# A change to a kernel

A Trainium2 kernel in raw Bass. Each change is traced through the code before it is run; then its result is given, and at the end why.

## The inputs

From the reference program:

~~~python
D_MODEL = 1024
BATCH = 1
SEQ = 128
DEPTH = 2
DEC_BATCH = 1
DEC_SEQ = 512
PAST_LEN = 128
GRID_W = 64
POS_BASE = 10000.0
N_EVEN = (DEPTH + 1) // 2
N_ODD = DEPTH // 2
N_DIR = 2
A_HEADS = 12
A_HEAD_DIM = 64
D_A = A_HEADS * A_HEAD_DIM
DECAY_LORA = 64
AAA_LORA = 64
GATE_LORA = 128
B_GROUPS = 4
B_GROUP_DIM = 64
D_B = B_GROUPS * B_GROUP_DIM
D_C = 512
CONV_WIDTH = 31
D_HEADS = 4
D_HEAD_DIM = 128
D_D = D_HEADS * D_HEAD_DIM
CHUNK = 128
N_EXPERTS = 16
D_EXPERT = 1024
EC_FACTOR = 2
RMS_EPS = 1e-6
LN_EPS = 1e-5
GN_EPS = 64e-5
kernel_name = 'hybrid_rwkv7_fnet_conformer_gmlp_ec_moe_diffusion_step'
~~~

The reference program's inputs, by name, type and shape:

~~~text
x_prompt: float32 [1, 128, 1024]
x_sample: float32 [1, 512, 1024]
state_wkv: float32 [1, 1, 2, 12, 64, 64]
c: float32 [1, 1024]
c_ctx: float32 [1024]
mod_w: float32 [2, 1024, 6144]
mod_b: float32 [2, 6144]
norm_mix: float32 [2, 1024]
norm_ffn: float32 [2, 1024]
final_norm: float32 [1024]
ev_w_in: float32 [1, 1024, 2560]
ev_w_out: float32 [1, 1024, 1024]
ev_mu_rkv: float32 [1, 3, 768]
ev_mu_wag: float32 [1, 3, 1024]
ev_w0: float32 [1, 2, 768]
ev_w1: float32 [1, 2, 1024, 64]
ev_w2: float32 [1, 2, 64, 768]
ev_a0: float32 [1, 2, 768]
ev_a1: float32 [1, 2, 1024, 64]
ev_a2: float32 [1, 2, 64, 768]
ev_g1: float32 [1, 1024, 128]
ev_g2: float32 [1, 128, 768]
ev_k_k: float32 [1, 768]
ev_k_a: float32 [1, 768]
ev_r_k: float32 [1, 12, 64]
ev_gn_w: float32 [1, 768]
ev_gn_b: float32 [1, 768]
od_w_in: float32 [1, 1024, 2048]
od_w_out: float32 [1, 1024, 1024]
od_conv_w: float32 [1, 31, 512]
od_conv_b: float32 [1, 512]
od_cln_g: float32 [1, 512]
od_cln_b: float32 [1, 512]
od_vln_g: float32 [1, 512]
od_vln_b: float32 [1, 512]
od_w_s: float32 [1, 4, 128, 128]
od_b_s: float32 [1, 4, 128]
moe_router: float32 [2, 1024, 16]
moe_router_b: float32 [2, 16]
moe_w_gate: float32 [2, 16, 1024, 1024]
moe_w_up: float32 [2, 16, 1024, 1024]
moe_w_down: float32 [2, 16, 1024, 1024]
~~~

## The kernel

This version passes the check below. Parts that the changes do not touch are left out, as marked.

~~~python
from contextlib import ExitStack, contextmanager
import numpy as np
import concourse.bass as bass
from concourse import mybir
ALU = mybir.AluOpType
ACT = mybir.ActivationFunctionType
AX = mybir.AxisListType
F32 = mybir.dt.float32
F32R = mybir.dt.float32r
U8 = mybir.dt.uint8
U32 = mybir.dt.uint32
P = 128
D = 1024
KC = D // P
NS, NP = 512, 128
T = NS + NP
NT = T // P
# ... lines 18 to 20 left out
HD = 64
# ... lines 22 to 26 left out
EXPH = float(np.exp(-0.5))
# ... lines 28 to 43 left out
NHPV = 12
# ... lines 45 to 49 left out
def build(nc, t):
    ctx = ExitStack()
    with ctx:
        def sb(name, shape, dt=F32):
            return ctx.enter_context(nc.sbuf_tensor(name, shape, dt))
        lasting, passing = {}, {}
        scope = []
        def sem(name):
            if name.startswith(("slab", "act_done", "dve_done", "pool_done", "sp_done", "pe_done", "swdma")):
                if name not in lasting:
                    lasting[name] = ctx.enter_context(nc.semaphore(name))
                return lasting[name]
            if name not in passing:
                passing[name] = scope[-1].enter_context(nc.semaphore(name))
            return passing[name]
# ... lines 65 to 80 left out
        ones = sb("ones", [P, P])
        eps = sb("eps", [P, 3])
# ... lines 83 to 87 left out
        def pair(q):
            return psf[:, q * 1024:q * 1024 + T]
# ... lines 90 to 148 left out
        def route_add(pe, i, w, src, seg, start=False, stop=False):
# ... lines 150 to 217 left out
        act_done, dve_done, pool_done, sp_done = (sem(e + "_done") for e in ("act", "dve", "pool", "sp"))
        @contextmanager
        def mixer_memory(layer):
            with ExitStack() as mem:
                mix = mem.enter_context(nc.sbuf_tensor(f"mix_{layer}", [P, KC, T], F32))
                lora = mem.enter_context(nc.sbuf_tensor(f"lora_{layer}", [P, 3, T], F32))
# ... lines 224 to 226 left out
                area = mem.enter_context(nc.sbuf_tensor(f"wk_{layer}", [P, size], F32))
# ... lines 228 to 237 left out
        def expert_memory(layer):
            with ExitStack() as mem:
                def tile(name, shape, dt=F32):
                    work[name] = mem.enter_context(nc.sbuf_tensor(f"{name}_{layer}", shape, dt))
# ... lines 242 to 323 left out
        def load_pair0(sp):
            win, w2 = first_weights()
# ... lines 326 to 361 left out
        def take_mods(dve, a, b, bank=6):
            dve.wait_ge(sem("mod_done"), 1).then_inc(sem("mod_done"), -1)
            out = mod[:, :, :, :, :].rearrange("p l s j r -> p (l s) j r")[:, a:b]
            bias = V("mod_b").rearrange("p (s j) -> p s j", j=KC)[:, a:b]
# ... lines 366 to 371 left out
        def take_gain(dve, l, n):
            part, g = ((1, "norm_mix"), (4, "norm_ffn"))[n]
            dve.scalar_tensor_tensor(gain[:, 2 * l + n], mod[:, l, part], 1.0,
                                        bcast(V(g, 8 * l, 8 * l + 8), 2, 2), ALU.add, ALU.mult).then_inc(dve_done, 1)
            dve.wait_ge(dve_done, 1).then_inc(dve_done, -1)
        def opening():
            mix, lora = work["mix"], work["lora"]
# ... lines 379 to 394 left out
            halves = ((0, NS), (NS, T))
            SUMS = 2
            with stage() as block:
# ... lines 398 to 423 left out
                def _(pool):
                    pool.memset(mean1024[:, :], 1.0 / D).then_inc(pool_done, 1)
                    pool.memset(mean512[:, :], 1.0 / 512).then_inc(pool_done, 1)
                    pool.memset(ones[:, :], 1.0).then_inc(pool_done, 1)
                    for n, v in enumerate((RMS_EPS, LN_EPS, GN_EPS)):
                        pool.memset(eps[:, n:n + 1], v).then_inc(pool_done, 1)
# ... lines 430 to 434 left out
                    col = C("poscol").rearrange("p (c w) -> p c w", c=4)
                    for c in range(KC):
                        g = x[:, c, 0:NS].rearrange("p (r w) -> p r w", w=64)
                        pos = bcast(row[:, c], 2, 64) if c < 4 else bcast(col[:, c - 4], 1, 8)
                        pool.tensor_tensor(g, g, pos, ALU.add).then_inc(pool_done, 1)
# ... lines 440 to 446 left out
                def _(pe):
# ... lines 448 to 468 left out
                    def low_rank(c):
                        for s in range(3):
                            pe.wait_ge(sem("xm_ready"), 1).then_inc(sem("xm_ready"), -1)
                            for a, b in halves:
                                last = pe.matmul(pair(s)[:, a:b], w1[:, c, s], xm[c % 2][:, s, a:b], start=c == 0, stop=c == KC - 1)
                            if c == KC - 1:
                                last.then_inc(sem("lora_ready"), 1)
                        if c < KC - 2:
                            last.then_inc(sem("xm_used"), 1)
# ... lines 478 to 511 left out
                def _(act):
                    def done(*names):
                        act.wait_ge(act_done, 1).then_inc(act_done, -1)
                        for name in names:
                            act.sem_inc(sem(name), 1)
                    act.wait_ge(sem("vec_in"), 16).then_inc(sem("vec_in"), -16)
                    act.activation(th, V("cond").rearrange("p (c r) -> p c r", r=2), ACT.Tanh, scale=0.5).then_inc(act_done, 1)
# ... lines 519 to 525 left out
                    for c in range(KC):
                        act.wait_ge(sem("scaled"), 1).then_inc(sem("scaled"), -1)
                        act.activation(h[:, c, 0:NS], h[:, c, 0:NS], ACT.Identity, scale=gain[:, 0, c, 0:1], bias=mod[:, 0, 0, c, 0:1]).then_inc(act_done, 1)
                        done("h_sample", "h_mixed")
                    act.wait_ge(sem("u_ready"), 1).then_inc(sem("u_ready"), -1)
                    for m in range(2):
                        act.activation(ufeat[:, m], pair(1 + m), ACT.Copy).then_inc(act_done, 1)
                    act.wait_ge(act_done, 2).then_inc(act_done, -2)
                    act.sem_inc(sem("u_sbuf"), 1)
                    for tt in range(NT):
                        act.wait_ge(sem("utok_ready"), 1).then_inc(sem("utok_ready"), -1)
                        act.activation(utok[:, tt].rearrange("p m k n -> p (m k n)"), ps[:, tt % 2], ACT.Copy).then_inc(sem("utok_copied"), 1)
                    for m in range(2):
                        act.wait_ge(sem("fourier_ready"), 1).then_inc(sem("fourier_ready"), -1)
                        act.activation(mix[:, HP + m], pair(1 + m), ACT.Copy).then_inc(sem("fourier_read"), 1)
                    for s in range(3):
                        act.wait_ge(sem("lora_ready"), 1).then_inc(sem("lora_ready"), -1)
                        act.activation(lora[:, s], pair(s), ACT.Copy if s == 1 else ACT.Tanh, scale=(1.0, 1.0, 0.5)[s]).then_inc(act_done, 1)
                        done(*(("half_sigmoid",) if s == 2 else ()))
                @block.vector
                def _(dve):
                    def done(n=1):
                        dve.wait_ge(dve_done, n).then_inc(dve_done, -n)
                    def prompt(c):
                        dve.wait_ge(sem("scaled_d"), 1).then_inc(sem("scaled_d"), -1)
                        dve.tensor_scalar(h[:, c, NS:T], h[:, c, NS:T], gain[:, 0, c, 1:2], mod[:, 0, 0, c, 1:2], ALU.mult, ALU.add).then_inc(dve_done, 1)
                        done()
                        dve.sem_inc(sem("h_prompt"), 1)
                    def mixed(c):
                        d, hc = dh[:, c % 2], h[:, c]
                        dve.wait_ge(sem("h_mixed"), 1).then_inc(sem("h_mixed"), -1)
                        dve.tensor_tensor(d[:, 1:T - 1], hc[:, 0:T - 2], hc[:, 2:T], ALU.add).then_inc(dve_done, 1)
# ... lines 558 to 561 left out
                        dve.scalar_tensor_tensor(d, d, 0.5, hc, ALU.mult, ALU.subtract).then_inc(dve_done, 1)
# ... lines 563 to 565 left out
                        mu = V("mu_wag").rearrange("p (s c) -> p s c", s=3)
                        for s in range(3):
                            dve.scalar_tensor_tensor(xm[c % 2][:, s], d, mu[:, s, c:c + 1], hc, ALU.mult, ALU.add).then_inc(sem("xm_ready"), 1)
# ... lines 569 to 572 left out
                    dve.scalar_tensor_tensor(th, th, 1.0, cond, ALU.add, ALU.mult).then_inc(dve_done, 1)
# ... lines 574 to 590 left out
                    dve.tensor_scalar(lora[:, 2], lora[:, 2], 0.5, 0.5, ALU.mult, ALU.add).then_inc(dve_done, 1)
# ... lines 592 to 604 left out
        def even_heads():
            mix, lora, wk = work["mix"], work["lora"], work["area"]
            ca = Carve()
            mat = ca(NT, 2, 2, 4, P)
            xx = ca(NT, 2, 2, 2, HD)
            yw = ca(NT, 2, 2, HD)
            us = Carve(ca.at - NT * 4 * HD)(2, NT, P)
            assert ca.at == PAIR0[0]
            win = ca(KC, 3, P)
# ... lines 614 to 620 stand in the diff
            kp = ca(2, NT, P)
            tokm = ca(NT, 4, P)
            vtok = ca(NT, P)
            s0 = ca(2, NT, P)
            rs = ca(4, P)
            bon = ca(T)
            lw0 = ca(T)
            rel = ca(2, NT, P + 1)
            eP = ca(2, NT, P + 1)
            eN = rel
            ec = ca(2, NT)
            ctr = ca(NT)
            stin = ca(2, HD)
            sout = ca(2, HD)
            stmp = ca(2, P)
            ecc = ca(2, NT)
# ... lines 637 to 644 stand in the diff
            lv = work["m8"]
            invT = lambda g, z, hh, lo, hi: xx[lo:hi, g, z, 0, hh]
            inv = lambda g, z, hh, lo, hi: xx[lo:hi, g, 1 - z, 1, hh]
# ... lines 648 to 655 left out
            halves = ((0, NS), (NS, T))
            Q, K, VV = 0, 1, 2
# ... lines 658 to 665 left out
            with stage() as block:
                @block.sync
                def _(sp):
# ... lines 669 to 671 left out
                    def load_vectors(i):
                        sp.dma_start(hpv, t["hpv"][bass.ds(i, 1)].rearrange("a p n -> p (a n)")).then_inc(sem("hpv_in"), 16)
                    def load_weights(i):
                        for s in (K, Q, VV):
                            sp.dma_start(win[:, :, s], wv[bass.ds(i, 1), s].rearrange("a p c n -> p (a c) n")).then_inc(sem("win_in"), 16)
                        sp.dma_start(w2, w2v[bass.ds(i, 1), :, 0:2].rearrange("a p s n -> p (a s) n")).then_inc(sem("win_in"), 16)
# ... lines 678 to 714 left out
                def _(pe):
                    HALF = ((0, HD), (HD, P))
                    def slot_read(n=1):
                        pe.wait_ge(sem("e_read"), n).then_inc(sem("e_read"), -n)
                    def project(s, q, chunks):
                        for c in chunks:
                            for a, b in halves:
                                last = pe.matmul(pair(q)[:, a:b], win[:, c, s], h[:, c, a:b], start=c == 0, stop=c == KC - 1)
                        if chunks[-1] == KC - 1:
                            last.then_inc(sem("e_ready"), 1)
                    def low_ranks(s, places):
                        for a, b in halves:
                            for z, q in enumerate(places):
# ... lines 728 to 733 stand in the diff
                            last = pe.matmul(pair(q)[:, a:b], headones, kk[:, a:b], start=True, stop=True)
                        last.then_inc(sem("e_ready"), 1)
                    def bonus():
                        pe.wait_ge(sem("bonus_in"), 1).then_inc(sem("bonus_in"), -1)
                        for a, b in halves:
                            last = pe.matmul(pair(1)[:, a:b], headones, shf[:, 0, a:b], start=True, stop=True)
                        last.then_inc(sem("bonus_sum"), 1)
# ... lines 741 to 751 stand in the diff
                        9: (lambda: project(VV, 0, (6,)),),
                        10: (lambda: project(VV, 0, (7,)),),
                    }
# ... lines 755 to 757 left out
                    def y_variance():
                        pe.wait_ge(sem("ysq_ready"), 1).then_inc(sem("ysq_ready"), -1)
                        for a, b in halves:
                            last = pe.matmul(pair(1)[:, a:b], headones, ysq[:, a:b], start=True, stop=True)
# ... lines 762 to 770 left out
                    def heads(following):
                        n = 0
                        for tt in range(NT):
                            if tt in QUERY_ENDS[:-1]:
                                pe.wait_ge(sem("feat_ready"), 1).then_inc(sem("feat_ready"), -1)
                            for z in range(2):
# ... lines 777 to 780 left out
                                for k, src in enumerate((nb, kp)):
                                    for hh in range(2):
                                        lo, hi = hh * HD, hh * HD + HD
                                        last = pe.matmul(ps[:, 4 + (n + 2 + hh) % 4, k * 256:(k + 1) * 256], src[lo:hi, z, tt], ar[lo:hi, z, tt], start=True, stop=True)
# ... lines 785 to 790 left out
                            for z in range(2):
                                pe.transpose(ps[:, tt % 2, z * P:(z + 1) * P], nb[:, z, tt], ident)
# ... lines 793 to 980 left out
                        for a, b in halves:
                            last = pe.matmul(pair(0)[:, a:b], wg, lora[:, 2, a:b], start=True, stop=True)
                        last.then_inc(sem("gate_ready"), 1)
                        pe.wait_ge(sem("y_sbuf"), 1).then_inc(sem("y_sbuf"), -1)
                        for a, b in halves:
                            last = pe.matmul(pair(2)[:, a:b], headones, ysb[:, a:b], start=True, stop=True)
                        last.then_inc(sem("ymean_ready"), 1)
                        if not following:
# ... lines 989 to 999 left out
                    project(K, 0, range(KC))
                    low_ranks(0, (1, 2))
                    slabs(18, 19)
                    slot_read(2)
                    low_ranks(1, (0, 1))
                    slabs(19, 20)
                    slot_read()
                    knorm(2)
                    slot_read()
                    project(Q, 0, range(KC))
                    slabs(20, 21)
                    slot_read()
                    project(VV, 1, range(KC))
                    slabs(21, 2 * PARTS)
                    slot_read(3)
# ... lines 1015 to 1019 left out
                def _(act):
                    def done(*names):
                        act.wait_ge(act_done, 1).then_inc(act_done, -1)
                        for name in names:
                            act.sem_inc(sem(name), 1)
                    def copy_raw(s, q, *names, parts=None):
                        if parts:
                            act.wait_ge(sem("keys_ready"), parts).then_inc(sem("keys_ready"), -parts)
# ... lines 1028 to 1053 stand in the diff
                        act.wait_ge(sem("k_ready"), 1).then_inc(sem("k_ready"), -1)
                        act.activation(kk, rkv[:, K], ACT.Square, scale=hv[:, HPV["k_k"]:HPV["k_k"] + 1]).then_inc(act_done, 1)
                        done("sq_ready")
                    def k_root(q):
                        act.wait_ge(sem("e_ready"), 1).then_inc(sem("e_ready"), -1)
                        act.activation(kk, pair(q), ACT.Sqrt).then_inc(act_done, 1)
                        done("e_read", "knorm_root")
                    def copy_r(j, bank):
                        act.wait_ge(sem("r_ready"), 1).then_inc(sem("r_ready"), -1)
                        n = len(steps[j])
                        act.activation(rs[:, 0:n], ps[:, bank, 0:n * P].rearrange("p (u n) -> p u n", u=n), ACT.Copy).then_inc(act_done, 1)
                        done("r_copied")
                    def copy_gate(*names):
                        act.wait_ge(sem("gate_ready"), 1).then_inc(sem("gate_ready"), -1)
                        act.activation(gate, pair(0), ACT.Copy).then_inc(act_done, 1)
                        done("gate_copied", "wg_free", *names)
                    def copy_bonus():
                        act.wait_ge(sem("bonus_sum"), 1).then_inc(sem("bonus_sum"), -1)
                        act.activation(shf[:, 0], pair(1), ACT.Copy).then_inc(act_done, 1)
                        done("bonus_read", "bonus_copied")
                    def y_root():
                        act.wait_ge(sem("yvar_ready"), 1).then_inc(sem("yvar_ready"), -1)
                        act.activation(root, pair(1), ACT.Sqrt, scale=1.0 / HD, bias=eps[:, 2:3]).then_inc(act_done, 1)
                        done("yroot_ready")
                    def heads(following):
                        for tt in range(NT):
                            act.wait_ge(sem("tok_ready"), 1).then_inc(sem("tok_ready"), -1)
                            act.activation(tokm[:, tt].rearrange("p u n -> p (u n)"), ps[:, tt % 2], ACT.Copy).then_inc(act_done, 1)
                            done("tok_copied")
                            if tt == 3:
                                act.wait_ge(sem("vtok_ready"), 1).then_inc(sem("vtok_ready"), -1)
                                act.activation(vtok.rearrange("p t n -> p (t n)"), pair(1), ACT.Copy).then_inc(act_done, 1)
                                done("vtok_copied")
                        y_root()
                        act.sem_inc(sem("yvar_read"), 1)
                        copy_r(0, 1)
                        for u in range(NZ):
# ... lines 1091 to 1096 stand in the diff
                                    copy_raw(K, 0, parts=NT)
                        for first, end, bank in CORNERS:
                            n = end - first
                            act.wait_ge(sem("corner_ready"), 1).then_inc(sem("corner_ready"), -1)
                            act.activation(mat[0:HD, first:end, 0, :, 0, HD:P], ps[0:HD, bank, 0:n * P].rearrange("p (t h n) -> p t h n", t=n, h=2), ACT.Copy).then_inc(act_done, 1)
                            act.activation(mat[HD:P, first:end, 1, :, 0, 0:HD], ps[HD:P, bank, 0:n * P].rearrange("p (t h n) -> p t h n", t=n, h=2), ACT.Copy).then_inc(act_done, 1)
                            act.wait_ge(act_done, 1).then_inc(act_done, -1)
# ... lines 1104 to 1109 stand in the diff
                            if following and j == ST - 1:
                                act.sem_inc(sem("states_read"), 1)
# ... lines 1112 to 1119 stand in the diff
                                act.activation(us[:, :, ST], ps[:, 7, 2 * P:4 * P].rearrange("p (u n) -> p u n", u=2), ACT.Copy).then_inc(act_done, 1)
                                act.wait_ge(act_done, 1).then_inc(act_done, -1)
                            done("u_copied")
                            if following:
                                if j == 0:
                                    decay_tanh(1, q=1)
# ... lines 1126 to 1138 stand in the diff
                        if following:
                            copy_gate("gate_read")
                            copy_bonus()
# ... lines 1142 to 1144 left out
                        act.activation(ysq, yc, ACT.Square).then_inc(act_done, 1)
                        done("ysq_ready")
                        if not following:
# ... lines 1148 to 1153 stand in the diff
                    k_squares()
                    rel_done()
                    exps(0)
                    k_root(2)
# ... lines 1158 to 1165 stand in the diff
                    copy_bonus()
                    act.activation(ysq, rkv[:, VV], ACT.Square).then_inc(act_done, 1)
                    done("ysq_ready")
# ... lines 1169 to 1172 left out
                def _(pool):
# ... lines 1174 to 1177 left out
                    with pool.Fori(0, HP) as i:
                        for s in (K, Q, VV):
                            src, out = proj[:, place[s]], shf[:, place[s]]
                            pool.wait_ge(sem("raw_ready"), 1).then_inc(sem("raw_ready"), -1)
                            pool.tensor_tensor(out[:, 1:T - 1], src[:, 0:T - 2], src[:, 2:T], ALU.add).then_inc(pool_done, 1)
                            pool.wait_ge(pool_done, 1).then_inc(pool_done, -1)
                            pool.tensor_copy(out[:, 0:NS + 1:NS], src[:, 1:NS + 2:NS]).then_inc(pool_done, 1)
                            pool.tensor_copy(out[:, NS - 1:T:NP], src[:, NS - 2:T - 1:NP]).then_inc(pool_done, 1)
# ... lines 1186 to 1192 left out
                        pool.tensor_tensor(mat[:, :, 0, :, 3], mat[:, :, 0, :, 3], mat[:, :, 1, :, 3], ALU.add).then_inc(pool_done, 1)
# ... lines 1194 to 1196 left out
                def _(dve):
                    def done(n=1):
                        dve.wait_ge(dve_done, n).then_inc(dve_done, -n)
                    def col(name, k=0):
                        n = HPV[name] + k
                        return hv[:, n:n + 1]
# ... lines 1203 to 1219 stand in the diff
                        dve.tensor_tensor(rel[:, z, :, 1:P + 1], rel[:, z, :, 1:P + 1], bcast(ctr, 2, P), ALU.subtract).then_inc(dve_done, 1)
                        dve.tensor_scalar(rel[:, z, :, 0], ctr, -1.0, None, ALU.mult).then_inc(dve_done, 1)
# ... lines 1222 to 1232 stand in the diff
                            dve.sem_inc(sem("k_shifted"), 1)
                        if s == Q:
                            dve.sem_inc(sem("r_shifted"), 1)
                    def normed_k():
                        dve.wait_ge(sem("knorm_root"), 1).then_inc(sem("knorm_root"), -1)
                        dve.tensor_scalar(kk, kk, 1e-12, None, ALU.max).then_inc(dve_done, 1)
                        done()
                        dve.reciprocal(kk, kk).then_inc(dve_done, 1)
                        done()
                        dve.scalar_tensor_tensor(kk, rkv[:, K], col("k_k"), kk, ALU.mult, ALU.mult).then_inc(dve_done, 1)
                        done()
                    inc, exc = slice(1, P + 1), slice(0, P)
                    fb = (eN[:, 0, :, inc], eP[:, 1, :, exc])
                    fr = (eP[:, 0, :, inc], eN[:, 1, :, exc])
                    fa = (eP[:, 0, :, exc], eN[:, 1, :, inc])
                    def tiles(ap):
                        return ap.rearrange("p (t n) -> p t n", t=NT)
# ... lines 1250 to 1258 stand in the diff
                        dve.wait_ge(sem("exp_ready"), 1).then_inc(sem("exp_ready"), -1)
                        dve.tensor_tensor(kp[:, z], tiles(kn), fb[z], ALU.mult).then_inc(dve_done, 1)
                        dve.tensor_copy(ec[:, z], eN[:, z, :, 0]).then_inc(dve_done, 1)
# ... lines 1262 to 1276 stand in the diff
                        for z in range(2):
                            dve.tensor_tensor(ar[:, z, :, 0], tiles(kk), fa[z], ALU.mult).then_inc(dve_done, 1)
                        done(2)
                    def queries(k, following):
                        a, b = QUERY_ENDS[k], QUERY_ENDS[k + 1]
                        if following:
                            dve.wait_ge(sem("ar_read"), 1).then_inc(sem("ar_read"), -1)
                        for z in range(2):
                            dve.tensor_tensor(ar[:, z, a:b, 1], tiles(rkv[:, Q])[:, a:b], fr[z][:, a:b], ALU.mult).then_inc(dve_done, 1)
                        done(2)
                        dve.sem_inc(sem("feat_ready"), 1)
                        if k == len(QUERY_ENDS) - 2:
                            dve.sem_inc(sem("invT_free"), 2 if following else 1)
                    def y_centred():
                        dve.wait_ge(sem("ymean_ready"), 1).then_inc(sem("ymean_ready"), -1)
                        dve.scalar_tensor_tensor(yc, pair(2), -1.0 / HD, ysb, ALU.mult, ALU.add).then_inc(dve_done, 1)
                        done()
                        dve.sem_inc(sem("yc_ready"), 1)
                    def y_rate(k):
                        if k == 0:
                            dve.wait_ge(sem("yroot_ready"), 1).then_inc(sem("yroot_ready"), -1)
                        dve.reciprocal(root[:, k * 160:(k + 1) * 160], root[:, k * 160:(k + 1) * 160]).then_inc(dve_done, 1)
                        done()
                    def y_scaled():
                        dve.tensor_tensor(yc, yc, root, ALU.mult).then_inc(dve_done, 1)
                        done()
                    def y_shifted():
                        dve.tensor_scalar(yc, yc, gnv[:, 0:1], gnv[:, 1:2], ALU.mult, ALU.add).then_inc(dve_done, 1)
                        done()
                        dve.tensor_tensor(yc, yc, bon, ALU.add).then_inc(dve_done, 1)
                        done()
                    def y_gated(slot):
                        dve.wait_ge(sem("gate_copied"), 1).then_inc(sem("gate_copied"), -1)
                        dve.tensor_tensor(mix[:, slot].rearrange("p a n -> p (a n)"), yc, gate, ALU.mult).then_inc(dve_done, 1)
                        done()
                    def bonus():
                        dve.wait_ge(sem("bonus_copied"), 1).then_inc(sem("bonus_copied"), -1)
                        dve.tensor_tensor(bon, shf[:, 0], rkv[:, VV], ALU.mult).then_inc(dve_done, 1)
                        dve.tensor_copy(gnv, hv[:, HPV["gn_w"]:HPV["gn_w"] + 2]).then_inc(dve_done, 1)
# ... lines 1316 to 1339 left out
                    def heads(i, following):
# ... lines 1341 to 1369 left out
                        def advance(j):
# ... lines 1371 to 1373 left out
                            dve.tensor_tensor(stmp[:, 0:2], ps[:, 4, 0:2 * P].rearrange("p (u n) -> p u n", u=2), cells_of(s0f, j), ALU.add).then_inc(dve_done, 1)
# ... lines 1375 to 1379 left out
                            if j == 0:
# ... lines 1381 to 1383 left out
                                        dve.tensor_scalar(sout[lo:hi, z], ps[lo:hi, 4, (2 + z) * P + lo:(2 + z) * P + hi], ec[lo:hi, z, ST:ST + 1], None, ALU.mult).then_inc(dve_done, 1)
                                done(4)
                                dve.sem_inc(sem("sout_ready"), 1)
# ... lines 1387 to 1401 stand in the diff
                            norm_features(0)
                            norm_features(1)
                            shift(Q)
                            key_queries(True)
# ... lines 1406 to 1415 stand in the diff
                            y_scaled()
                            y_shifted()
                            y_gated(slice(0, 1))
                    dve.wait_ge(sem("s0_zero"), 1).then_inc(sem("s0_zero"), -1)
                    vectors()
                    shift(K)
                    decay(0)
                    decay(1, (lw0, bon))
                    key_features(0)
                    key_features(1)
# ... lines 1426 to 1428 left out
                    shift(Q)
                    key_queries(False)
                    for k in range(2):
# ... lines 1432 to 1437 stand in the diff
                        take_gain(dve, l, n)
                    for i in range(HP - 1):
                        heads(i, True)
                    heads(HP - 1, False)
        def out_proj(l):
            with stage() as block:
# ... lines 1444 to 1483 left out
                def _(dve):
                    fold_router(dve, l)
                    dve.wait_ge(sem("x_back"), 16).then_inc(sem("x_back"), -16)
                    for m in range(KC):
# ... lines 1488 to 1490 left out
                        for r, a, b in SEGS:
                            dve.scalar_tensor_tensor(x[:, m, a:b], pair(OUT_AT[m])[:, a:b], mod[:, l, 2, m, r:r + 1], x[:, m, a:b], ALU.mult, ALU.add).then_inc(dve_done, 1)
# ... lines 1493 to 1495 left out
        def load_raw(sp, l, i, n):
            name, ee = (("moe_w_gate", 0), ("moe_w_up", 0), ("moe_w_gate", 1), ("moe_w_up", 1), ("moe_w_down", 0), ("moe_w_down", 1))[n // 2]
            w = t[name][l].rearrange("(q e) (k c p) n -> q e k p c n", e=2, k=2, p=P)
            src = w[i, ee, n % 2] if isinstance(i, int) else w[bass.ds(i, 1), ee, n % 2].rearrange("a p c n -> p (a c) n")
            sp.dma_start(raw[:, slot(l, n)], src).then_inc(sem(f"slab_raw{slot(l, n)}"), 16)
# ... lines 1501 to 1505 left out
        def routing(l):
# ... lines 1507 to 1513 left out
            warm = cv(1)
# ... lines 1515 to 1566 left out
            def route_scalar(act):
                act.activation(tokstat[:, 0], route_sums()[:, :, E], ACT.Sqrt, bias=eps[:, 0:1]).then_inc(sem("ms_root"), 1)
                act.activation(warm, eps[:, 0:1], ACT.Exp)
                act.wait_ge(sem("lg_ready"), 1).then_inc(sem("lg_ready"), -1)
                act.activation(aff, lg, ACT.Exp).then_inc(sem("exp_done"), 1)
# ... lines 1572 to 1577 left out
                act.activation(left[B, 0], ps[B, 6, 0:HALF_N], ACT.Copy).then_inc(sem("second_left"), 1)
                for n in range(2 * NT):
                    act.wait_ge(sem("turned"), 1).then_inc(sem("turned"), -1)
                    act.activation(hrow[:, n // 2, 512 * (n % 2):512 * (n % 2) + 512], ps[:, n % 4], ACT.Copy, scale=tokstat[:, 1, n // 2:n // 2 + 1]).then_inc(act_done, 1)
# ... lines 1582 to 1584 left out
            def route_vector(dve):
                def done(n=1):
                    dve.wait_ge(dve_done, n).then_inc(dve_done, -n)
# ... lines 1588 to 1595 left out
                dve.tensor_tensor(lg, lg, route_bias[:, :, :], ALU.add).then_inc(dve_done, 1)
# ... lines 1597 to 1599 left out
                dve.tensor_tensor(lg, lg, bcast(mx, 2, E), ALU.subtract).then_inc(sem("lg_ready"), 1)
                dve.wait_ge(sem("exp_done"), 1).then_inc(sem("exp_done"), -1)
                dve.tensor_reduce(mx, aff, AX.X, ALU.add).then_inc(dve_done, 1)
# ... lines 1603 to 1623 left out
                        dve.match_replace(left[0:top, (n + 1) % 3], m8v[0:top, k], left[0:top, n % 3], -1.0).then_inc(sem("without"), 1)
                        dve.wait_ge(sem("without"), 1).then_inc(sem("without"), -1)
# ... lines 1626 to 1628 left out
                dve.tensor_scalar(turned_vi[B, 0], pick[B, ::-1], float(HALF_N), None, ALU.add).then_inc(dve_done, 1)
                dve.tensor_copy(turned_vi[B, 1], m8v[B, ::-1]).then_inc(dve_done, 1)
                dve.tensor_scalar(vi[PR, 0, 0:CAPP], pick[PR, 0:CAPP], float(NS), None, ALU.add).then_inc(dve_done, 1)
# ... lines 1632 to 1968 left out
        def odd_mixer():
            PADW = 15
            W = T + 4 * PADW
            WO = W - 2 * PADW
# ... lines 1973 to 1988 left out
            root = cv(T)
# ... lines 1990 to 1995 left out
            place = lambda q: pair(turned(q) if q < 3 else q)
# ... lines 1997 to 2000 left out
            with stage() as block:
# ... lines 2002 to 2226 left out
                def _(dve):
# ... lines 2228 to 2247 left out
                    def taps(c, first, last):
                        for k in range(first, last):
                            src = xp[:, c, k:k + WO]
# ... lines 2251 to 2276 left out
                    def scale(dst, tag, c):
# ... lines 2278 to 2338 left out
def _constants():
# ... lines 2340 to 2355 left out
    col = np.concatenate([np.sin(ac), np.cos(ac)]).reshape(4, P, 64).transpose(1, 0, 2)
# ... lines 2357 to 2419 left out
~~~

## The check

Each version is built for the chip and then run in the instruction-level simulator with its race detector on. The run must end, and the outputs must be finite and agree with the reference within bounds. A version can fail by a data race, a semaphore race, a deadlock, NaN or inf, wrong values, a read of memory that it has not written, or a refusal by the build. The simulator fills memory that was never written with NaN and refuses most reads of bytes that still belong to an earlier tile. The race detector takes semaphore waits and drains, with what follows from them, as order. Queue order serves between TensorE's matmuls and transposes, except in the row-tile case below; on another engine it does not order a compute instruction's write after an earlier compute instruction's read, whatever the distance. It also counts as data races, when nothing orders them, two engines on one PSUM bank and 32-partition quadrant, reads included; two matmuls from different row tiles of one tiling mode into one bank and quadrant; and two Pool instructions in which different Q7 cores both read or both write the same 16 partitions, the cores being counted from each operand's start partition. A wait on an engine's compute instruction covers its earlier compute instructions. Most reads of SBUF or PSUM bytes last written under another tensor's name are refused, padding included.

## Change 1, to the kernel above

~~~diff
--- before.py
+++ after.py
@@ -614,7 +614,8 @@
             w2 = ca(2, P)
             wg = ca(P)
             hpv = ca(NHPV)
-            hv = ca(NHPV + 5)
+            hv = ca(NHPV + 13)
+            warm = ca(1)
             gnv = ca(2)
             ar = ca(2, NT, 2, P)
             nb = ca(2, NT, P)
@@ -637,8 +638,9 @@
             proj, shf, rkv, kk = x[:, 0:2], x[:, 2:4], x[:, 4:7], x[:, 7]
             lw = (lw0, kk)
             icl = (proj[:, 0], shf[:, 0])
-            ysb, yc, ysq, root, gate = proj[:, 0], proj[:, 1], lw0, rkv[:, 1], shf[:, 1]
-            place = (1, 0, 1)
+            ysb, yc, ysq, root, gate = proj[:, 1], proj[:, 0], lw0, rkv[:, 1], shf[:, 1]
+            place = (1, 0, 0)
+            HALF_MU, HALF_W0, HALF_A0, HALF_KA, ONE_MU, ONE_KA = 12, 15, 17, 20, 21, 24
             headones = C("headones")
             eye64 = C("eye64")
             tri = C("tri").rearrange("p (z n) -> p z n", z=2)
@@ -728,6 +730,10 @@
                                 last = pe.matmul(pair(q)[:, a:b], w2[z * HD:z * HD + HD, s], lora[z * HD:z * HD + HD, s, a:b], start=True, stop=True)
                                 if b == T:
                                     last.then_inc(sem("e_ready"), 1)
+                    def low_rank(s, z, q):
+                        for a, b in halves:
+                            last = pe.matmul(pair(q)[:, a:b], w2[z * HD:z * HD + HD, s], lora[z * HD:z * HD + HD, s, a:b], start=True, stop=True)
+                        last.then_inc(sem("e_ready"), 1)
                     def knorm(q):
                         pe.wait_ge(sem("sq_ready"), 1).then_inc(sem("sq_ready"), -1)
                         for a, b in halves:
@@ -741,11 +747,11 @@
                     def take_weights():
                         pe.wait_ge(sem("win_in"), 64).then_inc(sem("win_in"), -64)
                     FILL = {
-                        1: (lambda: slot_read(),),
-                        2: (lambda: slot_read(), lambda: low_ranks(1, (0, 1))),
+                        1: (lambda: low_rank(1, 0, 0), lambda: slot_read()),
+                        2: (lambda: slot_read(), lambda: low_rank(1, 1, 1)),
                         3: (lambda: slot_read(), lambda: project(Q, 0, (0, 1, 2))),
-                        4: (lambda: project(Q, 0, (3, 4, 5)),),
-                        5: (lambda: slot_read(), lambda: knorm(1), lambda: project(Q, 0, (6, 7))),
+                        4: (lambda: slot_read(), lambda: knorm(1), lambda: project(Q, 0, (3, 4))),
+                        5: (lambda: project(Q, 0, (5, 6, 7)),),
                         6: (lambda: slot_read(2), lambda: project(VV, 0, (0, 1))),
                         7: (lambda: project(VV, 0, (2, 3)),),
                         8: (lambda: project(VV, 0, (4, 5)),),
@@ -1028,26 +1034,29 @@
                         else:
                             act.wait_ge(sem("e_ready"), 1).then_inc(sem("e_ready"), -1)
                         if s == VV:
-                            act.wait_ge(sem("r_shifted"), 1).then_inc(sem("r_shifted"), -1)
+                            act.wait_ge(sem("icl_used"), 1).then_inc(sem("icl_used"), -1)
                         act.activation(proj[:, place[s]], pair(q), ACT.Copy).then_inc(act_done, 1)
                         done("raw_ready", "e_read", *names)
+                    def scale_raw(s):
+                        act.activation(rkv[:, s], proj[:, place[s]], ACT.Copy, scale=hv[:, ONE_MU + s:ONE_MU + s + 1]).then_inc(act_done, 1)
+                        done("raw_scaled")
                     def decay_tanh(z, lw=lw, q=None):
                         if z == 0:
                             act.wait_ge(sem("hv_act"), 1).then_inc(sem("hv_act"), -1)
                         act.wait_ge(sem("e_ready"), 1).then_inc(sem("e_ready"), -1)
-                        act.activation(lw[z], pair(1 - z if q is None else q), ACT.Tanh, scale=0.5, bias=hv[:, 12 + z:13 + z]).then_inc(act_done, 1)
+                        act.activation(lw[z], pair(1 - z if q is None else q), ACT.Tanh, scale=0.5, bias=hv[:, HALF_W0 + z:HALF_W0 + z + 1]).then_inc(act_done, 1)
                         done("e_read", "lw_ready")
                     def icl_tanh(z, q, *names):
                         act.wait_ge(sem("e_ready"), 1).then_inc(sem("e_ready"), -1)
                         if z == 0:
                             act.wait_ge(sem("k_shifted"), 1).then_inc(sem("k_shifted"), -1)
-                        act.activation(icl[z], pair(q), ACT.Tanh, scale=0.5, bias=hv[:, 14 + z:15 + z]).then_inc(act_done, 1)
+                        act.activation(icl[z], pair(q), ACT.Tanh, scale=0.5, bias=hv[:, HALF_A0 + z:HALF_A0 + z + 1]).then_inc(act_done, 1)
                         done("e_read", "icl_ready", *names)
                     def rel_done():
                         act.wait_ge(sem("rel_ready"), 1).then_inc(sem("rel_ready"), -1)
                     def exps(z):
-                        act.activation(eP[:, z], rel[:, z], ACT.Exp).then_inc(act_done, 1)
-                        act.activation(eN[:, z], rel[:, z], ACT.Exp, scale=-1.0).then_inc(act_done, 1)
+                        act.activation(eP[:, z], rel[:, z], ACT.Exp, scale=-EXPH / 2).then_inc(act_done, 1)
+                        act.activation(eN[:, z], rel[:, z], ACT.Exp, scale=EXPH / 2).then_inc(act_done, 1)
                         act.wait_ge(act_done, 1).then_inc(act_done, -1)
                         done("exp_ready")
                     def k_squares():
@@ -1091,6 +1100,9 @@
                             g, w = u % NT, 4 * HD if u < NZ - NT else 2 * HD
                             act.wait_ge(sem("yw_ready"), 1).then_inc(sem("yw_ready"), -1)
                             act.activation(yw[:, g].rearrange("p z h n -> p (z h n)")[:, 0:w], ps[:, mbank(g), 0:w], ACT.Copy).then_inc(sem("yw_copied"), 1)
+                            if following and u == NT + 2:
+                                act.activation(warm, eps[:, 0:1], ACT.Tanh).then_inc(act_done, 1)
+                                done()
                             if u == NZ - NT - 1:
                                 act.wait_ge(sem("tail_done"), 1).then_inc(sem("tail_done"), -1)
                                 if following:
@@ -1104,6 +1116,7 @@
                             done("corner_copied")
                         if following:
                             decay_tanh(0, q=2)
+                            scale_raw(K)
                         for j, cells in enumerate(steps):
                             if j:
                                 copy_r(j, 6)
@@ -1112,8 +1125,9 @@
                             if following and j == 1:
                                 rel_done()
                                 exps(0)
-                                rel_done()
                                 k_squares()
+                            if following and j == 2:
+                                scale_raw(Q)
                             act.wait_ge(sem("u_ready"), 1).then_inc(sem("u_ready"), -1)
                             act.activation(cells_of(usf, j), ps[:, 7, 0:2 * P].rearrange("p (u n) -> p u n", u=2), ACT.Copy).then_inc(act_done, 1)
                             if j == 0:
@@ -1126,13 +1140,15 @@
                                     icl_tanh(0, 0)
                                     icl_tanh(1, 1)
                                 if j == 1:
+                                    rel_done()
                                     exps(1)
                                     k_root(1)
                                     copy_raw(Q, 0)
                                 if j == ST - 1:
                                     copy_raw(VV, 0, "win_free")
+                                    scale_raw(VV)
                         if following:
-                            act.wait_ge(sem("ahead_done"), 1).then_inc(sem("ahead_done"), -1)
+                            act.wait_ge(sem("r_shifted"), 1).then_inc(sem("r_shifted"), -1)
                         act.wait_ge(sem("y_ready"), 1).then_inc(sem("y_ready"), -1)
                         act.activation(ysb, pair(3), ACT.Copy).then_inc(act_done, 1)
                         done("y_sbuf", *(() if following else ("mat_free",)))
@@ -1148,6 +1164,7 @@
                             y_root()
                     copy_raw(K, 0)
                     decay_tanh(0, q=1)
+                    scale_raw(K)
                     decay_tanh(1, (lw0, bon), 2)
                     icl_tanh(0, 0)
                     icl_tanh(1, 1)
@@ -1158,8 +1175,11 @@
                     rel_done()
                     exps(1)
                     copy_raw(Q, 0)
+                    scale_raw(Q)
                     copy_raw(VV, 1, "win_free")
+                    scale_raw(VV)
                     copy_rows(act)
+                    act.wait_ge(sem("r_shifted"), 1).then_inc(sem("r_shifted"), -1)
                     act.wait_ge(sem("ahead_done"), 1).then_inc(sem("ahead_done"), -1)
                     act.sem_inc(sem("gate_read"), 1)
                     act.sem_inc(sem("gate_copied"), 1)
@@ -1203,17 +1223,16 @@
                     def vectors():
                         dve.wait_ge(sem("hpv_in"), 16).then_inc(sem("hpv_in"), -16)
                         dve.tensor_copy(hv[:, 0:NHPV], hpv).then_inc(dve_done, 1)
-                        dve.tensor_scalar(hv[:, 12:16], hpv[:, 3:7], 0.5, None, ALU.mult).then_inc(dve_done, 1)
-                        dve.tensor_scalar(hv[:, 16:17], hpv[:, 8:9], -1.0, 1.0, ALU.mult, ALU.add).then_inc(dve_done, 1)
-                        done(3)
+                        dve.tensor_scalar(hv[:, HALF_MU:ONE_MU], hpv[:, 0:9], 0.5, None, ALU.mult).then_inc(dve_done, 1)
+                        dve.tensor_scalar(hv[:, ONE_MU:ONE_KA], hpv[:, 0:3], -1.0, 1.0, ALU.mult, ALU.add).then_inc(dve_done, 1)
+                        dve.tensor_scalar(hv[:, ONE_KA:ONE_KA + 1], hpv[:, 8:9], -0.5, 1.0, ALU.mult, ALU.add).then_inc(dve_done, 1)
+                        done(4)
                         dve.sem_inc(sem("hv_act"), 1)
                         dve.sem_inc(sem("hpv_free"), 1)
                     def decay(z, lw=lw):
                         dve.wait_ge(sem("lw_ready"), 1).then_inc(sem("lw_ready"), -1)
-                        dve.tensor_scalar(lw[z], lw[z], -EXPH / 2, -EXPH / 2, ALU.mult, ALU.add).then_inc(dve_done, 1)
-                        done()
                         for tt in range(NT):
-                            dve.tensor_tensor_scan(rel[:, z, tt, 1:P + 1], ones[:, :], lw[z][:, tt * P:(tt + 1) * P], 0.0, ALU.mult, ALU.add).then_inc(dve_done, 1)
+                            dve.tensor_tensor_scan(rel[:, z, tt, 1:P + 1], ones[:, :], lw[z][:, tt * P:(tt + 1) * P], 0.0, ALU.add, ALU.add).then_inc(dve_done, 1)
                         done(NT)
                         dve.tensor_scalar(ctr, rel[:, z, :, P], 0.5, None, ALU.mult).then_inc(dve_done, 1)
                         done()
@@ -1222,11 +1241,9 @@
                         done(2)
                         dve.sem_inc(sem("rel_ready"), 1)
                     def shift(s):
-                        src, out = proj[:, place[s]], shf[:, place[s]]
                         dve.wait_ge(sem("shf_ready"), 1).then_inc(sem("shf_ready"), -1)
-                        dve.scalar_tensor_tensor(out, out, 0.5, src, ALU.mult, ALU.subtract).then_inc(dve_done, 1)
-                        done()
-                        dve.scalar_tensor_tensor(rkv[:, s], out, col("mu", s), src, ALU.mult, ALU.add).then_inc(dve_done, 1)
+                        dve.wait_ge(sem("raw_scaled"), 1).then_inc(sem("raw_scaled"), -1)
+                        dve.scalar_tensor_tensor(rkv[:, s], shf[:, place[s]], hv[:, HALF_MU + s:HALF_MU + s + 1], rkv[:, s], ALU.mult, ALU.add).then_inc(dve_done, 1)
                         done()
                         if s == K:
                             dve.sem_inc(sem("k_ready"), 1)
@@ -1250,9 +1267,7 @@
                     def key_features(z):
                         kn, b = lw0, icl[z]
                         dve.wait_ge(sem("icl_ready"), 1).then_inc(sem("icl_ready"), -1)
-                        dve.tensor_scalar(b, b, 0.5, 0.5, ALU.mult, ALU.add).then_inc(dve_done, 1)
-                        done()
-                        dve.tensor_scalar(kn, b, col("k_a"), hv[:, 16:17], ALU.mult, ALU.add).then_inc(dve_done, 1)
+                        dve.tensor_scalar(kn, b, hv[:, HALF_KA:HALF_KA + 1], hv[:, ONE_KA:ONE_KA + 1], ALU.mult, ALU.add).then_inc(dve_done, 1)
                         done()
                         dve.tensor_tensor(kn, kn, rkv[:, K], ALU.mult).then_inc(dve_done, 1)
                         done()
@@ -1262,15 +1277,16 @@
                         done(2)
                     def norm_features(z):
                         b = icl[z]
-                        dve.scalar_tensor_tensor(b, b, -1.0, kk, ALU.mult, ALU.mult).then_inc(dve_done, 1)
+                        dve.scalar_tensor_tensor(b, b, 1.0, kk, ALU.add, ALU.mult).then_inc(dve_done, 1)
                         done()
-                        dve.tensor_tensor(nb[:, z], tiles(b), fb[z], ALU.mult).then_inc(dve_done, 1)
+                        dve.scalar_tensor_tensor(nb[:, z], tiles(b), -0.5, fb[z], ALU.mult, ALU.mult).then_inc(dve_done, 1)
                         done()
+                        if z == 1:
+                            dve.sem_inc(sem("icl_used"), 1)
                     def bonus_input():
                         dve.scalar_tensor_tensor(shf[:, 0], rkv[:, Q], col("r_k"), rkv[:, K], ALU.mult, ALU.mult).then_inc(dve_done, 1)
                         done()
                         dve.sem_inc(sem("bonus_in"), 1)
-                        dve.sem_inc(sem("ahead_done"), 1)
                     def key_queries(following):
                         if following:
                             dve.wait_ge(sem("states_read"), 1).then_inc(sem("states_read"), -1)
@@ -1387,15 +1403,15 @@
                                 dve.sem_inc(sem("s_read"), 1)
                         if following:
                             vectors()
+                            decay(0)
                             shift(K)
-                            decay(0)
                         advance(0)
                         if following:
                             decay(1)
                             key_features(0)
+                            key_features(1)
                         advance(1)
                         if following:
-                            key_features(1)
                             normed_k()
                         advance(2)
                         if following:
@@ -1406,10 +1422,9 @@
                             shift(VV)
                             bonus_input()
                             queries(0, True)
+                            queries(1, True)
                         y_centred()
                         dve.sem_inc(sem("ymean_read"), 1)
-                        if following:
-                            queries(1, True)
                         if not following:
                             for k in range(4):
                                 y_rate(k)
@@ -1432,6 +1447,7 @@
                         queries(k, False)
                     shift(VV)
                     bonus_input()
+                    dve.sem_inc(sem("ahead_done"), 1)
                     take_mods(dve, EARLY, PARTS, 5)
                     dve.sem_inc(sem("ymean_read"), 1)
                     for l, n in ((0, 1), (1, 0), (1, 1)):
~~~

### Trace

1. Hunks in order.
 - Carve: `hv` goes from NHPV+5 to NHPV+13 columns and `warm` is added; 36 bytes per partition.
 - Aliases: `ysb` and `yc` swap between `proj[:, 0]` and `proj[:, 1]`; V's place goes from 1 to 0; the hv columns are renamed.
 - PE: a single `low_rank(s, z, q)`; FILL 1, 2, 4 and 5 are rearranged over pairs 0 and 1.
 - ACT helpers: `copy_raw(VV)` waits `icl_used`; a new `scale_raw` writes `rkv` and raises `raw_scaled`; bias columns and exp scales change.
 - ACT heads: a warm Tanh; `scale_raw` calls; the second `rel_done()` moves from the top of j==1 to after `u_copied`; `r_shifted` replaces `ahead_done` before `ysb`.
 - ACT prologue: `scale_raw` calls and an `r_shifted` wait.
 - DVE: `vectors`, `decay`, `shift`, `key_features` and `norm_features` have their arithmetic folded; `decay(0)` precedes `shift(K)`; `key_features(1)` precedes `advance(1)`; both `queries` precede `y_centred`.

2. hv columns. `hv[:, 12:21]` takes 0.5·hpv[0:9], 9 columns; `hv[:, 21:24]` takes 1−mu; column 24 takes 1−0.5·k_a. The width is 12+13 = 25, so the last index is 24. HALF_W0=15 matches hpv 3, HALF_A0=17 matches hpv 5, HALF_KA=20 matches hpv 8. `done(4)` covers four increments. Closed.

3. Arithmetic. The scan with ALU.add, ALU.add gives (1+state)+tanh, a running sum of 1+tanh; the exp scales ∓EXPH/2 restore the old factor. `shift` gives (1−mu)·src + 0.5·mu·sum, equal to src + mu(0.5·sum − src). `norm_features` gives −0.5(1+tanh)·kk·fb, equal to −icl·kk·fb. `key_features` agrees through 1−0.5k_a+0.5k_a·tanh. Values close.

4. Is `rkv[:, K]`, which is also `root`, overwritten too early by `scale_raw(K)`? The call follows `decay_tanh(0, q=2)`, which waits `hv_act`; that comes from `vectors()` after its DVE `done(4)`, and a DVE completion covers earlier DVE instructions. Any y tail issued before `vectors()` is therefore covered. The place of that tail and the `tail_done` increment lie in left-out lines; nothing printed contradicts them.

5. New places. V raw goes to `proj[:, 0]`, the same bytes as `icl[0]`. `copy_raw(VV)` waits `icl_used`, raised by `norm_features(1)` after `done()`, so both icl readers are finished, including `shf[:, 0]`, which Pool rewrites only after `raw_ready`. `y_centred` writes `yc` = `proj[:, 0]` after `shift(VV)` waited `shf_ready` and `raw_scaled`, so Pool's and ACT's reads are over. `ysb` = `proj[:, 1]` holds Q raw until `r_shifted`, which ACT waits for. `gate` = `shf[:, 1]` held Q's shifted sum, covered by the same wait. Closed.

6. Does replacing `ahead_done` expose pair(2), banks 4 and 5? The mean matmul follows `y_sbuf`, which follows `r_shifted`. The DVE order is `advance(0)`, `advance(1)`, `advance(2)`, norm features, `shift(Q)`: every bank 4 read precedes `r_shifted`. Closed.

7. Counts. `raw_scaled` may reach 2 if V's increment lands before `shift(Q)` waits; both increments come from ACT in order, as with `xm_ready` raised three times against waits of 1, so Q's increment meets Q's wait. `r_shifted` has one wait per `shift(Q)`, in the prologue and in each following head. `icl_used` likewise has one per `norm_features(1)`; the prologue's call is in left-out lines.

8. FILL. ACT's `e_read` order is K, d0, d1, i0, i1, k_root, Q, V. FILL holds 6 slot reads before and after. The old low ranks wrote pair(1) after FILL's first two reads and needed d1, the third, so at least K's read was taken earlier. `low_rank(1, 0, 0)` into pair(0) needs just K's read. `low_rank(1, 1, 1)` comes after two more reads, hence d1. FILL 4's read is i1, before `knorm(1)` into pair(1). Closed as far as the printed lines reach.

9. Deadlock from the new order? DVE's `key_features(1)` before `advance(1)` needs `exps(1)`, which ACT runs after u step 1; that step needs only `advance(0)`. `shift(K)` before `advance(0)` needs `scale_raw(K)`, issued before the j loop. FILL 4's `knorm` needs `k_squares`, issued before ACT's u wait at j=1. No cycle appears.

10. The moved `rel_done()`. The alias is `lw = (lw0, kk)`, so `decay_tanh(1, q=1)` writes `kk` at j=0, and `decay(1)` on DVE reads it: `tensor_tensor_scan(rel[:, z, tt, 1:P + 1], ones[:, :], lw[z][:, tt * P:(tt + 1) * P], ...)`, five scans. `k_squares` on ACT writes the same bytes: `act.activation(kk, rkv[:, K], ACT.Square, ...)`.
 Before the change, ACT at j=1 ran `rel_done()`, `exps(0)`, `rel_done()`, `k_squares()`: the second wait consumed the `rel_ready` of `decay(1)`, raised after its scans.
 Now it runs `rel_done()`, `exps(0)`, `k_squares()`, with the second `rel_done()` only after `u_copied`.

11. Does another wait cover it? In the first following head, `decay(0)` raises `rel_ready` to 1; `shift(K)` raises `k_ready`; `advance(0)` runs; then `decay(1)` starts its scans. ACT at j=1 waits `r_ready` for step 1, which needs state from `advance(0)`, not `decay(1)`. `rel_done()` is met by 1 and leaves 0. `exps(0)` waits only on its own `act_done`. `k_squares` waits `k_ready`, raised by `shift(K)` before `decay(1)`. The FILL entries wait ACT's d1, i0 and i1 reads, and of DVE i0 waits only for `k_shifted`. None carries the end of `decay(1)`'s scans. The two engines are independent by the Trainium skill's architecture overview, which calls unsynchronized access to the same memory a hazard; ACT's Square of `kk` is unordered with DVE's scan reads. The prologue escapes, since there `decay(1, (lw0, bon))` uses `bon`.

12. Remaining: the warm Tanh reads `eps`, writes its own column and is waited for; both `queries` before `y_centred` touch only `ar` and `rkv`. No fault there.

13. Weighing: the arithmetic, counts and places close, while the write of `kk` at j=1 has lost its only ordering with `decay(1)`. The missing order holds on every schedule, and timing decides only whether values also go wrong. The forecast is a data race on `kk`, ACT write against DVE read, in the first following head.

Verdict before the run: it fails with a data race (chance of passing: 5 in 100).

### Result

The version failed with a data race.

~~~text
RaceCondition: Single-core race (core 0)
WRITE(x) without proper synchronization with prior op READ(x) which is DVE instruction #277, but this WRITE is only synchronized with DVE instructions through #268.
Prior Instruction I-6815 : DVE TensorScalarPtr out=[dt.float32@wk_0_set+30130:[[32416, 128], [1, 128]]] in=[dt.float32@ones_set:[[128, 128], [1, 128]], 0, dt.float32@x_set+4992:[[5120, 128], [1, 128]]] op0=AluOpType.add reverse0=False op1=AluOpType.add reverse1=False apply_transpose=False is_tensor_scalar_addr=False is_scalar_tensor_tensor=True is_tensor_tensor_scan=True negate_second_output=False  update:S[dve_done]++1
Current Instruction I-5280 : ACT Activation out=[dt.float32@x_set+4480:[[5120, 128], [1, 640]]] in=[dt.float32@x_set+3200:[[5120, 128], [1, 640]], 0, dt.float32@wk_0_set+17555:[[32416, 128], [1, 1]], 0] func=ActivationFunctionType.Square  update:S[act_done]++1
~~~

## Trying a fix

Steps 10 and 11 found this fault. The prior op is `decay(1)`'s fifth scan: `x_set+4992` is `kk` (4480) plus 512, DVE #277. The writer is `k_squares`' Square into 4480, synchronized through #268 only. The repair is to put `decay(1)`'s `rel_done()` before `k_squares()`.

~~~diff
--- before.py
+++ after.py
@@ -1126,4 +1126,5 @@
                                 rel_done()
                                 exps(0)
+                                rel_done()
                                 k_squares()
                             if following and j == 2:
@@ -1141,5 +1142,4 @@
                                     icl_tanh(1, 1)
                                 if j == 1:
-                                    rel_done()
                                     exps(1)
                                     k_root(1)
~~~

The second `rel_ready` is raised after `decay(1)`'s scans, so the Square waits for every read of `kk`. The count stays at two waits per head, and `exps(1)` keeps its order. A cycle is unlikely: `decay(1)` needs `advance(0)` and the tanh of j=0, both ahead of this wait. What remains is a fault hidden by the first, most likely around `queries(1, True)` before `y_centred`, whose `ar_read` partner is not printed. Chance of passing: 80 in 100.

The patched version passed the check.

The pass confirms that the earlier wait cures the fault, with two waits on `rel_ready` in each following head as before; the patched version was not run on a chip. It takes back that one move, which let `k_squares` and the step-1 `u_ready` copy run beside `decay(1)`, and keeps the rest of change 1. The feared trouble around `ar_read`, a guess at left-out lines, did not show. No other printed place needs the mend.

## Why change 1 failed

The deciding rule is the check's: semaphore waits and drains, with what follows from them, give order. Before the change, the second `rel_done()` at j == 1 protected `kk`: it consumed the `rel_ready` that `decay(1)` raises after `done(NT)`, so the Square came after all the scans.

On a chip the hazard is real as well, since the Trainium skill's architecture overview says the engines run in parallel and unsynchronized access to the same memory is a hazard; wrong values there are not run.

The trace in hindsight. The forecast was right, and by the real cause. Steps 10 and 11 decided it. One sentence of step 12 is false: `queries` does not touch only `ar` and `rkv`, since it also reads `fr[z]`, which lies in `eP` and `eN`, and it waits `ar_read`; the slip did no harm, because the patched version keeps both calls before `y_centred` and passes. Step 4 rested on left-out lines for the y tail and `tail_done`, step 6 for the parts of DVE's `heads` and `advance` that are not printed, step 7 for the prologue's `norm_features(1)`, and step 8 for the rest of FILL's run. The patched version keeps every other edit of change 1, so its pass settles, for the simulator, the doubts of steps 4 to 9 about places, counts and cycles.

To carry over. When a wait is moved later past another instruction of its engine, list the bytes, under every alias, that the awaited work and that instruction share and at least one of them writes, and any PSUM bank and 32-partition quadrant that both touch, reads included, and check whether a remaining wait or drain before the instruction follows from the end of the awaited work's use of them.
